# A change to a kernel

A Trainium2 kernel in raw Bass. Each change is traced through the code before it is run; then its result is given, and at the end why.

## The inputs

From the reference program:

~~~python
D_MODEL = 1024
BATCH = 1
SEQ = 1024
DEPTH = 1
CTX_LEN = 256
GRID_W = 64
D_MIX = D_MODEL
MLSTM_HEADS = 4
MLSTM_HEAD_DIM = D_MODEL // 8
D_MLSTM = MLSTM_HEADS * MLSTM_HEAD_DIM
FOURIER_GROUPS = 8
FOURIER_GROUP_DIM = (D_MIX - D_MLSTM) // FOURIER_GROUPS
D_FOURIER = FOURIER_GROUPS * FOURIER_GROUP_DIM
N_DIRS = 2
N_GATE_COLS = N_DIRS * 2 * MLSTM_HEADS
D_IN_PROJ = 4 * D_MLSTM + N_GATE_COLS + D_FOURIER
SPLITS = (2 * D_MLSTM, 3 * D_MLSTM, 4 * D_MLSTM, 4 * D_MLSTM + N_GATE_COLS)
CHUNK = 128
CONV_K = 3
N_EXPERTS = 64
TOP_K = 8
D_EXPERT = D_MODEL // 4
ROUTED_SCALE = 2.5
EXPERT_BLOCK = 128
DEEPNORM_ALPHA = (2.0 * DEPTH) ** 0.25
DEEPNORM_BETA = (8.0 * DEPTH) ** -0.25
LN_EPS = 1e-5
kernel_name = "hybrid_mlstm_fourier_moe_diffusion_block"
_drawn_inputs = setup_inputs
def setup_inputs(seed: int = 0) -> dict:
    key = jax.random.key(seed)
    ks = jax.random.split(key, 24)
    def nrm(k, shape, scale):
        return scale * jax.random.normal(k, shape, jnp.float32)
    f_bias = jnp.linspace(3.0, 6.0, MLSTM_HEADS, dtype=jnp.float32)
    gate_b = jnp.stack([nrm(ks[9], (DEPTH, N_DIRS, MLSTM_HEADS), 0.1),
                        f_bias + nrm(ks[10], (DEPTH, N_DIRS, MLSTM_HEADS), 0.1)], axis=2)
    return {
        "x": nrm(ks[0], (BATCH, SEQ, D_MODEL), 1.0),
        "c": nrm(ks[1], (BATCH, D_MODEL), 1.0),
        "ctx": nrm(ks[2], (BATCH, CTX_LEN, D_MODEL), 1.0),
        "c_ctx": nrm(ks[3], (D_MODEL,), 1.0),
        "w_ada": nrm(ks[4], (DEPTH, D_MODEL, 6 * D_MODEL), 0.5 * D_MODEL ** -0.5),
        "b_ada": nrm(ks[5], (DEPTH, 6 * D_MODEL), 0.02),
        "w_in": nrm(ks[6], (DEPTH, D_MODEL, D_IN_PROJ), D_MODEL ** -0.5),
        "conv_w": nrm(ks[7], (DEPTH, CONV_K, CONV_K, 2 * D_MLSTM), 1.0 / CONV_K),
        "conv_b": nrm(ks[8], (DEPTH, 2 * D_MLSTM), 0.02),
        "gate_b": gate_b,
        "head_g": 1.0 + nrm(ks[11], (DEPTH, D_MLSTM), 0.02),
        "w_out": nrm(ks[12], (DEPTH, D_MIX, D_MODEL), DEEPNORM_BETA * D_MIX ** -0.5),
        "ln1_g": 1.0 + nrm(ks[13], (DEPTH, D_MODEL), 0.02),
        "ln1_b": nrm(ks[14], (DEPTH, D_MODEL), 0.02),
        "w_router": nrm(ks[15], (DEPTH, D_MODEL, N_EXPERTS), D_MODEL ** -0.5),
        "router_bias": nrm(ks[16], (DEPTH, N_EXPERTS), 0.01),
        "w_expert_gu": nrm(ks[17], (DEPTH, N_EXPERTS, D_MODEL, 2 * D_EXPERT), D_MODEL ** -0.5),
        "w_expert_down": nrm(ks[18], (DEPTH, N_EXPERTS, D_EXPERT, D_MODEL), DEEPNORM_BETA * D_EXPERT ** -0.5),
        "w_shared_gu": nrm(ks[19], (DEPTH, D_MODEL, 2 * D_EXPERT), D_MODEL ** -0.5),
        "w_shared_down": nrm(ks[20], (DEPTH, D_EXPERT, D_MODEL), DEEPNORM_BETA * D_EXPERT ** -0.5),
        "ln2_g": 1.0 + nrm(ks[21], (DEPTH, D_MODEL), 0.02),
        "ln2_b": nrm(ks[22], (DEPTH, D_MODEL), 0.02),
    }
def setup_inputs(seed=0):
    import zlib
    import numpy as np
    out = dict(_drawn_inputs(seed))
    spreads = {}
    factors = {'ctx': 7.257,
     'c_ctx': 5.605,
     'conv_b': 8.0,
     'head_g': 33.219,
     'ln2_g': 7.511,
     'ln2_b': 7.771}
    for name, (base, spread) in spreads.items():
        noise = np.random.default_rng([zlib.crc32(name.encode()), seed]).standard_normal(out[name].shape)
        drawn = base * np.exp(spread * noise) if base else spread * noise
        out[name] = __import__('jax').numpy.asarray(drawn.astype(out[name].dtype))
    for name, factor in factors.items():
        out[name] = (out[name] * factor).astype(out[name].dtype)
    return out
~~~

## The kernel

This version passes the check below. Parts that the changes do not touch are left out, as marked.

~~~python
from contextlib import ExitStack
import numpy as np
import concourse.bass as bass
from concourse import mybir
P = 128
D = 1024
KT = D // P
SEQ = 1024
CTX = 256
NTC = CTX // P
NTX = SEQ // P
NT = NTC + NTX
# ... lines 13 to 82 left out
def build(nc, a, out):
    ctx = ExitStack()
    with ctx:
# ... lines 86 to 240 left out
        gcol = sb("gcol", 2)
# ... lines 242 to 257 left out
        def cols(t, o, n):
            return t[:, o:o + n] if isinstance(o, int) else t[:, bass.ds(o, n)]
# ... lines 260 to 299 left out
        S = sem
        @block.sync
        def _(sp):
# ... lines 303 to 393 left out
            def expert_rows(e):
                return slice(e * P, e * P + P) if isinstance(e, int) else bass.ds(e * P, P)
# ... lines 396 to 464 left out
        def _(pool):
            def rstd_of(var_ready, v, col, done):
                pool.wait_ge(*var_ready)
                pool.tensor_scalar(veps[:, col:col + 1], v, EPS, None, ALU.add).then_inc(S("pool_step"), 1)
                n["p"] += 1
                pool.wait_ge(S("pool_step"), n["p"])
                pool.tensor_tensor(rstd[:, col:col + 1], veps[:, col:col + 1], cst[:, C_HALF:C_HALF + 1], ALU.pow).then_inc(S(done), 1)
# ... lines 472 to 537 left out
            def gather(col, p, nth):
                pool.tensor_copy(idxg[:, p:p + 1], idxT[:, col]).then_inc(S("idx_copied"), 1)
# ... lines 540 to 587 left out
        def _(act):
# ... lines 589 to 707 left out
            def shared_hT(j):
                act.wait_ge(S("sht_done"), j + 1)
                if j >= 2:
                    act.wait_ge(S("sdown_done"), j - 1)
                copy(hTLh[:, j % 2], bank(7)[:, 0:2 * P].rearrange("p (k n) -> p k n", k=2)).then_inc(S("s_hT"), 1)
            def shared_y(j):
                act.wait_ge(S("sdown_done"), j + 1)
                if j >= 2:
                    act.wait_ge(S(f"acc_out{j % 2}"), 16 * (j // 2))
                copy(yB[:, j % 2], psY).then_inc(S("sy_act"), 1)
            def t_high(j):
                act.wait_ge(S("mlp_evac"), TT_EVAC_0 + j + 1)
                if j >= 2:
                    act.wait_ge(S("sgu_done"), j - 1)
                copy(thigh[j % 2], tT[:, :, P * j:P * j + P]).then_inc(S("t_high"), 1)
            def w_high(par, chunks):
                for c in chunks:
                    copy(cols(wsplit, (1 - par) * (2 * WE) + 1024 * c, 1024), cols(raw, (1 - par) * WE + 1024 * c, 1024)).then_inc(S("hi_split"), 1)
            act.wait_ge(S("ws_in"), 48)
            act.wait_ge(S("mixt_done"), NTX)
            for c in range(4):
                copy(wsguh[:, 1024 * c:1024 * c + 1024], wsgu[:, 1024 * c:1024 * c + 1024]).then_inc(S("ws_hi"), 1)
            for j in range(NTX - 2):
                t_evac(j)
            t_high(0)
            t_evac(NTX - 2)
            act.wait_ge(S("x1_mv"), NTX)
            t_high(1)
            shared_silu(0)
            t_evac(NTX - 1)
            act.wait_ge(S("routed"), NTX)
            act.activation(sc, bank(2), ACT.Sigmoid).then_inc(S("mlp_evac"), 1)
            t_high(2)
            shared_silu(1)
            act.wait_ge(S("wsd_in"), 16)
            for i in range(2):
                act.wait_ge(S(f"x1_out{i}"), 64)
            for c in range(2):
                copy(wsdh[:, 1024 * c:1024 * c + 1024], wsd[:, 1024 * c:1024 * c + 1024]).then_inc(S("ws_hi"), 1)
            shared_hT(0)
            t_high(3)
            for j in range(2, NTX):
                shared_silu(j)
                shared_hT(j - 1)
                if j < NTX - 1:
                    shared_y(j - 2)
                if j + 2 < NTX:
                    t_high(j + 2)
            act.wait_ge(S("table_ready"), 1)
            act.wait_ge(S("pad_out"), 16)
            act.wait_ge(S("gu_ready"), 1)
            w_high(0, range(2))
            shared_y(NTX - 3)
            shared_hT(NTX - 1)
            w_high(0, range(2, 4))
            shared_y(NTX - 2)
            act.wait_ge(S("dn_ready"), 1)
            w_high(0, range(4, 5))
            shared_y(NTX - 1)
            w_high(0, range(5, 6))
            def x_high(b, p):
                act.wait_ge(S("m_xt"), b + 1)
                if isinstance(b, int) and b == 1:
                    copy(xTh[p], psY).then_inc(S("m_xh"), 1)
                else:
                    copy(xTh[p], psum[:, 0:1024]).then_inc(S("m_xh"), 1)
            def h_high(b):
                act.wait_ge(S("m_ht"), b + 1)
                copy(hTh, bank(7)[:, 0:2 * P]).then_inc(S("m_hh"), 1)
            def y_evac(b, p):
                act.wait_ge(S("block_done"), b + 2)
                act.wait_ge(S(f"added{p}"), 8 * (b - p) + 16)
                copy(yB[:, p], psY).then_inc(S("m_y"), 1)
            def silu(b, p):
                act.wait_ge(S("m_gu"), b + 1)
                act.activation(sg[:, p], bank(3 + p)[:, 0:DE], ACT.Silu).then_inc(S("m_sg"), 1)
            act.sem_inc(S("m_y"), 1)
            x_high(0, 0)
            x_high(1, 1)
            act.wait_ge(S("gu_ready"), 2)
# ... lines 788 to 797 stand in the diff
                else:
                    with act.If_ne(act.to_reg(here[0]), 0):
                        act.wait_ge(S("dn_ready"), here[1] + 2)
                        act.sem_inc(S("passed"), 1)
                        w_high(1 - (here[1] & 1), range(4, 6))
                first, par1 = following[0], 1 - (following[1] & 1)
                with act.If_ne(act.to_reg(first), 0):
                    act.wait_ge(S("gu_ready"), following[1] + 2)
                    act.sem_inc(S("passed"), 1)
                    w_high(par1, range(2))
                silu(b, p)
                with act.If_ne(act.to_reg(first), 0):
                    w_high(par1, range(2, 4))
            def word(b):
                return word_of(act, b)
            step(1, 1, None, fields(word(1)))
            act.wait_ge(S("table_ready"), 2)
            for i in range(2):
                act.wait_ge(S(f"acc_out{i}"), 64)
            rest = act.value_load(pairs_rest[0:1, 0:1], min_val=NE // 2 - 1, max_val=MAXB // 2 - 1)
            with act.Fori(0, rest) as i:
                one, two, three = pair_of(act, i)[0:3]
                step(2 * i + 2, 0, one, two)
                step(2 * i + 3, 1, two, three)
            h_high(2 * rest + 1)
            act.wait_ge(S("added0"), 16 * rest + 16)
            act.wait_ge(S("z_ready"), 1)
            copy(zh[0], z_full[0]).then_inc(S("z_high"), 1)
            act.wait_ge(S("block_done"), 2 * rest + 3)
            act.wait_ge(S("z_ready"), 2)
            copy(zh[1], z_full[1]).then_inc(S("z_high"), 1)
            for j in range(NTX):
                y = YBANKS[j % 3]
                act.wait_ge(S("y_acc"), j + 1)
                act.activation(squares[j % 2], y, ACT.Copy, accum_out=ysum[:, j:j + 1]).then_inc(S("y_step"), 1)
                act.wait_ge(S("y_step"), 2 * j + 1)
                act.activation(ymean[:, j:j + 1], ysum[:, j:j + 1], ACT.Copy, scale=-1.0 / D).then_inc(S("y_step"), 1)
                act.wait_ge(S("y_step"), 2 * j + 2)
                act.activation(squares[j % 2], y, ACT.Square, bias=ymean[:, j:j + 1], accum_out=yvar[:, j:j + 1]).then_inc(S("y_mv"), 1)
        @block.tensor
        def _(pe):
            mm = pe.matmul
            pe.wait_ge(S("sil_ready"), 1)
            for m in range(2):
                for kc in range(8):
                    if kc % 4 == 0:
                        pe.wait_ge(S(f"ada_in{2 * m + kc // 4}"), 16)
                    for h in range(2):
                        ins = mm(bank(4 + 2 * m + h)[0:2, :], silc[:, 2 * kc:2 * kc + 2], ada[m][:, kc, 512 * h:512 * h + 512], start=(kc == 0), stop=(kc == 7))
                ins.then_inc(S("ada_mm"), 1)
            def modulation_columns():
                pe.wait_ge(S("front_dve"), 2)
                for v in range(2):
                    for k in range(8):
                        o = 16 * v + 2 * k
                        ins = pe.transpose(bank(4)[:, o:o + 2], rows01[v][:, k::8], cst[0:2, C_ID:C_ID + 2])
                ins.then_inc(S("ada_mm"), 1)
            def tokens_evacuated(q):
                if q < 8:
                    return S("uT_act"), q + 1
                return (S("uT_dve"), (q - 8) // 2 + 1) if q % 2 else (S("uT_act"), 8 + (q - 8) // 2 + 1)
            pe.wait_ge(S("const_in"), 16)
            for g, (t0, nt) in enumerate(GROUPS):
                pe.wait_ge(S("xn_ready"), t0 + nt)
                for k in range(8):
                    q = 8 * g + k
                    if q == 4:
                        modulation_columns()
                    if q >= 4:
                        pe.wait_ge(*tokens_evacuated(q - 4))
                    for i in range(nt):
                        ins = pe.transpose(bank(q % 4)[:, P * i:P * i + P], xin[t0 + i][:, k::8], ident)
                    ins.then_inc(S("tr_done"), 1)
            pe.wait_ge(S("uT_act"), 16)
            pe.wait_ge(S("uT_dve"), 8)
            pe.wait_ge(S("wf_in"), 16)
            pe.wait_ge(S("front_dve"), MOD_READY_0 + 1)
            for i in range(8):
                c, h = i // 2, i % 2
                if i >= 2:
# ... lines 878 to 1123 left out
            mm(below, lt_r, mkv, start=True, stop=True)
            for i in range(NTX - 1):
                mm(below[:, i + 1:], ones_r, mkv[:, i].unsqueeze(1).to_broadcast([P, NTX - 1 - i, NE]), start=False, stop=True, skip_group_check=True)
            pe.wait_ge(S("mask_sum"), 1)
            mm(bank(1)[:, 0:NE], ones_r, mask_sum, start=True, stop=True).then_inc(S("route_mm"), 1)
            shared_turn(1)
            shared_down(0)
            shared_gu(3)
            shared_turn(2)
            shared_down(1)
            shared_gu(4)
            shared_turn(3)
            pe.wait_ge(S("route_step"), EB_READY)
            mm(bank(1)[0:1, 0:P], ebc, ident, start=True, stop=True)
            mm(bank(1)[0:1, P:2 * P], xid, ident, start=True, stop=True).then_inc(S("route_mm"), 1)
            slots_of(0)
            shared_down(2)
            for j in (5, 6):
                shared_gu(j)
                shared_turn(j - 1)
                slots_of(2 * j - 9)
                slots_of(2 * j - 8)
                shared_down(j - 2)
            shared_gu(7)
            for j in (5, 6, 7):
                slots_of(j)
            shared_turn(6)
            shared_down(5)
            shared_turn(7)
            shared_down(6)
            shared_down(7)
            def x_transposes(b, p, landed):
                pe.wait_ge(S(f"gathered{p}"), landed)
                if not isinstance(b, int):
                    pe.wait_ge(S("m_xb"), b)
                elif b == 1:
                    pe.wait_ge(S("sy_act"), NTX)
                elif b > 1:
                    pe.wait_ge(S("m_xb"), b)
                for k in range(8):
                    ins = pe.transpose(bank(5 + k // 4 if isinstance(b, int) and b == 1 else k // 4)[:, P * (k % 4):P * (k % 4) + P], xg[:, p, 0:D][:, k::8], ident)
                ins.then_inc(S("m_xt"), 1)
            def part(par, low, o):
                return cols(wsplit, (1 - par) * (2 * WE) + (WE * low + o), 512)
            def gate_up(b, p, par, e):
                pe.wait_ge(S("m_xb"), b + 1)
                for k in range(8):
                    if k % 2 == 0:
                        pe.wait_ge(S("lo_split"), 6 * e + (k // 2 + 1))
                    xk, xl = (x[:, P * k:P * k + P] for x in (xTh[p], xTl[p]))
                    mm(bank(3 + p), xk, part(par, 0, 512 * k), start=(k == 0), stop=False)
                    mm(bank(3 + p), xk, part(par, 1, 512 * k), start=False, stop=False)
                    ins = mm(bank(3 + p), xl, part(par, 0, 512 * k), start=False, stop=(k == 7))
                ins.then_inc(S("m_gu"), 1)
            def h_transposes(b, p):
                pe.wait_ge(S("m_hx"), b + 1)
                for k in range(2):
                    ins = pe.transpose(bank(7)[:, P * k:P * k + P], hx[:, p, k::2], ident)
                ins.then_inc(S("m_ht"), 1)
            def down(b, par, e, first=5):
                pe.wait_ge(S("m_hT"), b + 1)
                if first == 5:
                    pe.wait_ge(S("m_y"), b + 1)
                else:
                    pe.wait_ge(S("m_xb"), b + 2)
                pe.wait_ge(S("lo_split"), 6 * e + 6)
                for h in range(2):
                    for k in range(2):
                        hk, hl = (x[:, P * k:P * k + P] for x in (hTh, hTl))
                        o = 4096 + 1024 * k + 512 * h
                        mm(bank(first + h), hk, part(par, 0, o), start=(k == 0), stop=False)
                        mm(bank(first + h), hk, part(par, 1, o), start=False, stop=False)
                        ins = mm(bank(first + h), hl, part(par, 0, o), start=False, stop=(k == 1))
                ins.then_inc(S("block_done"), 1)
            def word(b):
                return word_of(pe, b)
            pe.wait_ge(S("table_ready"), 1)
            pe.sem_inc(S("block_done"), 1)
            x_transposes(0, 0, 16)
            x_transposes(1, 1, 16)
# ... lines 1204 to 1211 stand in the diff
            pe.wait_ge(S("table_ready"), 2)
            rest = pe.value_load(pairs_rest[0:1, 0:1], min_val=NE // 2 - 1, max_val=MAXB // 2 - 1)
            with pe.Fori(0, rest) as i:
                (_, o1), (_, o2), (_, o3) = pair_of(pe, i)[0:3]
                step(2 * i + 2, 0, 16 * i + 32, o1, o2)
                step(2 * i + 3, 1, 16 * i + 48, o2, o3)
            h_transposes(2 * rest + 1, 1)
            w0 = word(2 * rest + 1)
            down(2 * rest + 1, w0 & 1, w0 & 63, 0)
            def result(j):
                return [YBANKS[j % 3][:, 512 * h:512 * h + 512] for h in range(2)]
            def add_first(j):
                by_pe = j % 2 == 1
                if j >= 3:
                    pe.wait_ge(S("y_used"), j - 2)
                pe.wait_ge(S("z_split"), 1)
                if by_pe:
                    if j < 6:
                        pe.wait_ge(S("rows2_in"), 128)
                    else:
                        pe.wait_ge(S("tail_in"), 48)
                for h, y in enumerate(result(j)):
                    o = slice(512 * h, 512 * h + 512)
                    if by_pe:
                        mm(y, alphaI, x1_in[j][:, o], start=True, stop=False)
                    mm(y, hot[:, 0, j], zh[0][:, o], start=not by_pe, stop=False)
                    mm(y, hot[:, 0, j], zl[0][:, o], start=False, stop=False)
            def add_rest(j):
                pe.wait_ge(S("prepared"), 2)
                pe.wait_ge(S("z_split"), 2)
                for h, y in enumerate(result(j)):
                    o = slice(512 * h, 512 * h + 512)
                    mm(y, hot[:, 1, j], zh[1][:, o], start=False, stop=False)
                    mm(y, hot[:, 1, j], zl[1][:, o], start=False, stop=False)
                pe.wait_ge(S("y_ready"), j + 1)
                for h, y in enumerate(result(j)):
                    ins = mm(y, ident, yres[j][:, 512 * h:512 * h + 512], start=False, stop=True)
                ins.then_inc(S("y_acc"), 1)
            add_first(0)
            add_first(1)
            pe.wait_ge(S("z_ready"), 2)
            add_first(2)
            for j in range(NTX):
                if j >= 3:
                    add_first(j)
                add_rest(j)
        @block.vector
        def _(dve):
            n = {"c": 0}
            def link(ins):
                n["c"] += 1
                ins.then_inc(S("dve_step"), 1)
                dve.wait_ge(S("dve_step"), n["c"])
            tt, ts, stt = dve.tensor_tensor, dve.tensor_scalar, dve.scalar_tensor_tensor
            def moments(x, o, done, st=stats):
                dve.bn_stats(st[:, 0:6], x[:, 0:512])
                link(dve.bn_stats(st[:, 6:12], x[:, 512:1024]))
                dve.bn_aggr(o, st[:, 0:12]).then_inc(S(done), 1)
            def norm(t):
                dve.wait_ge(S("rstd_ready"), t + 1)
                ts(xin[t], xin[t], mv[:, 2 * t:2 * t + 1], rstd[:, t:t + 1], ALU.subtract, ALU.mult).then_inc(S("xn_ready"), 1)
            def u_evac(g):
                t0, nt = GROUPS[g]
                w = 0 if g else 1
                for k in range(1, 8, 2):
                    dve.wait_ge(S("tr_done"), 8 * g + k + 1)
                    ts(uT[:, k, P * t0:P * (t0 + nt)], bank((8 * g + k) % 4)[:, 0:P * nt], modc[:, 16 + 2 * k + w:17 + 2 * k + w],
                       modc[:, 2 * k + w:2 * k + w + 1], ALU.mult, ALU.add).then_inc(S("uT_dve"), 1)
            def measure(t):
                dve.wait_ge(S(f"tile_in{XG[t]}"), 16 * XG.count(XG[t]))
                moments(xin[t], mv[:, 2 * t:2 * t + 2], "mv_ready", hst if t % 2 else stats)
            def modulation_rows(v):
                dve.wait_ge(S("b_in"), 32)
                dve.wait_ge(S("ada_mm"), v + 1)
                for h in range(2):
                    r01 = rows01[v][:, 512 * h:512 * h + 512]
                    ins = stt(r01, r01, float(v), bank(4 + 2 * v + h)[0:2, :], ALU.add, ALU.add)
                ins.then_inc(S("front_dve"), 1)
            for t in range(NT - 2):
                measure(t)
# ... lines 1292 to 1629 left out
            link(ts(filled, nfill, cst[:, C_P:C_P + 1], None, ALU.is_le))
            link(dve.tensor_reduce(xid, filled, AX, ALU.add))
            ts(xid, xid, float(NE - 1), None, ALU.min).then_inc(S("route_step"), 1)
            rest_, pairs_, experts_ = (pairs_rest[:, i:i + 1] for i in range(3))
            link(ts(rest_, bend[0:1, NE - 1:NE], 1.0, None, ALU.add))
            link(ts(rest_, rest_, 1, None, ALU.arith_shift_right))
            link(ts(rest_, rest_, -1.0, None, ALU.add))
            link(ts(experts_, nfill[0:1, NE - 1:NE], 0.0, None, ALU.add))
            link(ts(pairs_, nfill[0:1, NE - 1:NE], 1.0, None, ALU.add))
            link(ts(pairs_, pairs_, 1, None, ALU.arith_shift_right))
            expert, first, ordinal, more_come = trows
            def table_experts():
                dve.wait_ge(S("route_mm"), POS_DONE_0 + 2)
                dve.tensor_copy(tbl[:, T_X:T_X + P], bank(1)[0:1, P:2 * P])
                link(dve.tensor_copy(expert, bank(1)[0:1, 0:P]))
                link(tt(first[:, 1:P], expert[:, 1:P], expert[:, 0:P - 1], ALU.not_equal))
                link(dve.memset(first[:, 0:1], 1.0))
            def table_words():
                link(dve.tensor_tensor_scan(ordinal, first, zrow[0:1, :], 0.0, ALU.add, ALU.add))
                link(ts(more_come, ordinal, nfill[0:1, NE - 1:NE], None, ALU.is_lt))
                link(tt(first, first, more_come, ALU.mult))
                link(stt(more_come, first, 64.0, ordinal, ALU.mult, ALU.add))
                link(stt(more_come, expert, 128.0, more_come, ALU.mult, ALU.add))
                link(ts(tbl[:, T_WORD:T_WORD + P], more_come, -1.0, None, ALU.add))
                link(dve.memset(tbl[:, P:P + 2], 0))
            def table_pairs():
                half = P // 2
                pair = more_come[:, 0:half]
                one = slice(1, P, 2)
                link(stt(pair, first[:, one], 64.0, ordinal[:, one], ALU.mult, ALU.add))
                link(stt(pair, ordinal[:, one], -512.0, pair, ALU.mult, ALU.add))
                for row, weight in ((first, 128.0), (ordinal, -512.0)):
                    link(stt(pair[:, 0:half - 1], row[:, 2:P:2], weight, pair[:, 0:half - 1], ALU.mult, ALU.add))
                    link(stt(pair[:, 0:half - 1], row[:, 3:P:2], 2.0 * abs(weight), pair[:, 0:half - 1], ALU.mult, ALU.add))
                link(stt(pair[:, 0:half - 1], expert[:, 3:P:2], 2048.0, pair[:, 0:half - 1], ALU.mult, ALU.add))
                link(stt(pair[:, 0:half - 2], expert[:, 4:P:2], 131072.0, pair[:, 0:half - 2], ALU.mult, ALU.add))
                link(ts(tbl[:, T_PAIR:T_PAIR + half], pair, -1.0, None, ALU.add))
                dve.sem_inc(S("table_ready"), 1)
            def onehots(j):
                if j >= NOH:
                    dve.wait_ge(S("onehot_used"), j - NOH + 1)
                tt(oneP[:, j % NOH], iota.unsqueeze(1).to_broadcast([P, TOPK, P]),
                   p8[:, TOPK * j:TOPK * j + TOPK].unsqueeze(2).to_broadcast([P, TOPK, P]), ALU.is_equal)
                for k in range(TOPK):
                    q = TOPK * j + k
                    ins = ts(oneB[:, j % NOH, k], iota, b8[:, q:q + 1], cst[:, C_TOK + q:C_TOK + q + 1], ALU.is_equal, ALU.mult)
                ins.then_inc(S("onehot_ready"), 1)
            t_split(4)
            onehots(0)
            shared(3)
            shared_low(2)
            t_split(5)
            onehots(1)
            table_experts()
            onehots(2)
            shared(4)
            shared_low(3)
            t_split(6)
            onehots(3)
            table_words()
            onehots(4)
            shared(5)
            shared_low(4)
            t_split(7)
            onehots(5)
            onehots(6)
            shared(6)
            shared_low(5)
            onehots(7)
            dve.wait_ge(S("onehot_used"), NTX)
            link(ts(Ttmp, bank(2)[:, 0:P], 0.0, float(SEQ + 1), ALU.is_equal, ALU.mult))
            link(dve.memset(idxT[:, P:P + 3], SEQ))
            stt(idxT[:, 0:P], bank(2)[:, 0:P], -1.0, Ttmp, ALU.add, ALU.add).then_inc(S("route_step"), 1)
            dve.wait_ge(S("route_step"), IDX_READY)
            dve.sem_inc(S("table_ready"), 1)
            shared(7)
            shared_low(6)
            table_pairs()
            shared_low(7)
            def word(b):
# ... lines 1710 to 1715 stand in the diff
                else:
                    tt(xTl[p], psum[:, 0:1024], xTh[p].bitcast(F32), ALU.subtract).then_inc(S("m_xb"), 1)
            def h_low(b):
                dve.wait_ge(S("m_hh"), b + 1)
                tt(hTl, bank(7)[:, 0:2 * P], hTh.bitcast(F32), ALU.subtract).then_inc(S("m_hT"), 1)
            def w_low(e, par, chunks):
                for c in chunks:
                    dve.wait_ge(S("hi_split"), 6 * e + (c + 1))
                    high = cols(wsplit, (1 - par) * (2 * WE) + 1024 * c, 1024).bitcast(F32)
                    tt(cols(wsplit, (1 - par) * (2 * WE) + (WE + 1024 * c), 1024), cols(raw, (1 - par) * WE + 1024 * c, 1024), high,
                       ALU.subtract).then_inc(S("lo_split"), 1)
            def h_rows(b, p):
                dve.wait_ge(S("m_xb"), b + 1)
                dve.wait_ge(S("m_sg"), b + 1)
                stt(hx[:, p], bank(3 + p)[:, DE:2 * DE], gcol[:, p:p + 1], sg[:, p], ALU.mult, ALU.mult).then_inc(S("m_hx"), 1)
            w_low(0, 0, range(4))
            dve.wait_ge(S("sdown_done"), NTX)
            w_low(0, 0, range(4, 6))
            x_low(0, 0, (word(0) >> 7) & 63)
            x_low(1, 1, (word(1) >> 7) & 63)
# ... lines 1736 to 1743 stand in the diff
                    with dve.If_ne(dve.to_reg(here[0]), 0):
# ... lines 1745 to 1754 stand in the diff
            with dve.Fori(0, rest) as i:
                one, two, three, col3, col4 = pair_of(dve, i)
                step(2 * i + 2, 0, one, two, col3)
                step(2 * i + 3, 1, two, three, col4)
            h_low(2 * rest + 1)
            dve.wait_ge(S("tail_in"), 16)
            dve.wait_ge(S("block_done"), 2 * rest + 2)
            tt(z_full[0], psY, g2B, ALU.mult).then_inc(S("z_ready"), 1)
            link(ts(alphaI, ident, ALPHA, None, ALU.mult))
            link(dve.tensor_copy(den[:, 0:1], idxT[:, bass.ds(2 * rest, 1)]))
            for j in range(NTX):
                ins = ts(hot[:, 0, j], iota, den[:, 0:1], -float(P * j), ALU.subtract, ALU.is_equal)
            link(ins)
            def z_low(b):
                dve.wait_ge(S("z_high"), b + 1)
                tt(zl[b], z_full[b], zh[b].bitcast(F32), ALU.subtract).then_inc(S("z_split"), 1)
            def finish(i):
                y = YBANKS[i % 3]
                dve.wait_ge(S("y_mv"), NTX + i + 1)
                stt(yres[i], y, ymean[:, i:i + 1], lg2, ALU.add, ALU.mult).then_inc(S("y_used"), 1)
                dve.wait_ge(S("y_used"), i + 1)
                dve.wait_ge(S("y_rstd"), NTX + i + 1)
                stt(yres[i], yres[i], rstd[:, i:i + 1], lb2, ALU.mult, ALU.add).then_inc(S("out_ready"), 1)
            z_low(0)
            dve.wait_ge(S("block_done"), 2 * rest + 3)
            tt(z_full[1], psum[:, 0:1024], g2B, ALU.mult).then_inc(S("z_ready"), 1)
            z_low(1)
            for j in range(NTX):
                y = yres[j]
                dve.wait_ge(S(f"tile_in{YG[j]}"), 32 + 16 * YG.count(YG[j]))
                if j % 2:
                    tt(y, y, g2B, ALU.mult).then_inc(S("y_ready"), 1)
                else:
                    link(tt(y, y, g2B, ALU.mult))
                    if j == 0:
                        dve.wait_ge(S("rows2_in"), 128)
                    if j == 6:
                        dve.wait_ge(S("tail_in"), 48)
                    stt(y, x1_in[j], ALPHA, y, ALU.mult, ALU.add).then_inc(S("y_ready"), 1)
                if j >= 2:
                    finish(j - 2)
            finish(NTX - 2)
            finish(NTX - 1)
def kernel(**inputs):
    import concourse.bacc as bacc
    from concourse.bass_utils import run_bass_kernel_spmd
    def flat(name):
        return np.asarray(inputs[name])
    const, dft = constant_tiles()
    w_in = flat("w_in")[0]
    cc = np.stack([flat("c")[0], flat("c_ctx")], axis=-1).reshape(P, 16)
    gate_b = flat("gate_b")[0]
    arrays = {
        "toks": np.concatenate([flat("ctx")[0], flat("x")[0]], axis=0),
        "cc": cc,
        "const": const,
        "dft": dft,
        "w_ada": flat("w_ada")[0],
        "b_ada": flat("b_ada"),
        "w_qk": w_in[:, 0:2 * DM],
        "w_vog": w_in[:, 2 * DM:4 * DM + 16],
        "w_f": w_in[:, 4 * DM + 16:],
        "conv_wt": flat("conv_w")[0].reshape(9, 8, P).transpose(2, 1, 0).reshape(P, 72),
        "conv_bt": flat("conv_b")[0].reshape(8, P).T,
        "gate_bt": np.pad(gate_b.transpose(0, 2, 1), ((0, 0), (0, 28), (0, 0))).reshape(64, 2)[0:RP],
        "head_g": flat("head_g"),
        "w_out": flat("w_out")[0],
        "ln1_g": flat("ln1_g"), "ln1_b": flat("ln1_b"), "ln2_g": flat("ln2_g"), "ln2_b": flat("ln2_b"),
        "w_router": flat("w_router")[0],
        "router_bias": flat("router_bias"),
        "w_gu": flat("w_expert_gu")[0].reshape(NE * P, 8 * 2 * DE),
        "w_dn": flat("w_expert_down")[0].reshape(NE * P, 2 * D),
        "w_shared_gu": flat("w_shared_gu")[0],
        "w_shared_down": flat("w_shared_down")[0],
    }
    nc = bacc.Bacc("TRN2", target_bir_lowering=False, num_devices=1)
    feed, aps = {}, {}
    for name, v in arrays.items():
        v = np.ascontiguousarray(v)
        feed[f"in_{name}"] = v
# ... lines 1835 to 1839 left out
~~~

## The check

Each version is built for the chip and then run in the instruction-level simulator with its race detector on. The run must end, and the outputs must be finite and agree with the reference within bounds. A version can fail by a data race, a semaphore race, a deadlock, NaN or inf, wrong values, a read of memory that it has not written, or a refusal by the build. The simulator fills memory that was never written with NaN and refuses most reads of bytes that still belong to an earlier tile.

## Change 1, to the kernel above

~~~diff
--- before.py
+++ after.py
@@ -788,10 +788,10 @@
             w_high(1, range(4))
             silu(0, 0)
             def step(b, p, here, following):
-                h_high(b - 1)
                 if here is not None:
                     y_evac(b - 2, p)
                 x_high(b + 1, 1 - p)
+                h_high(b - 1)
                 if here is None:
                     act.wait_ge(S("dn_ready"), 2)
                     w_high(1, range(4, 6))
@@ -1204,8 +1204,8 @@
             gate_up(0, 0, 0, 0)
             pe.wait_ge(S("sy_act"), NTX)
             def step(b, p, landed, o0, o1):
+                x_transposes(b + 1, 1 - p, landed)
                 h_transposes(b - 1, 1 - p)
-                x_transposes(b + 1, 1 - p, landed)
                 gate_up(b, p, o1 & 1, o1)
                 down(b - 1, o0 & 1, o0)
             step(1, 1, 32, word(0) & 63, word(1) & 63)
@@ -1710,6 +1710,8 @@
                 return word_of(dve, b)
             def x_low(b, p, col):
                 dve.wait_ge(S("m_xh"), b + 1)
+                if not isinstance(b, int) or b > 1:
+                    dve.wait_ge(S("m_hx"), b - 1)
                 dve.tensor_copy(gcol[:, p:p + 1], xg[:, p, D:XW][:, bass.ds(col, 1)])
                 if isinstance(b, int) and b == 1:
                     tt(xTl[p], psY, xTh[p].bitcast(F32), ALU.subtract).then_inc(S("m_xb"), 1)
@@ -1736,8 +1738,8 @@
             w_low(1, 1, range(4))
             h_rows(0, 0)
             def step(b, p, here, following, col):
+                x_low(b + 1, 1 - p, col)
                 h_low(b - 1)
-                x_low(b + 1, 1 - p, col)
                 if here is None:
                     w_low(1, 1, range(4, 6))
                 else:
@@ -1745,10 +1747,10 @@
                         w_low(here[1] + 1, 1 - (here[1] & 1), range(4, 6))
                 first, e1, par1 = following[0], following[1] + 1, 1 - (following[1] & 1)
                 with dve.If_ne(dve.to_reg(first), 0):
-                    w_low(e1, par1, range(2))
+                    w_low(e1, par1, range(1))
                 h_rows(b, p)
                 with dve.If_ne(dve.to_reg(first), 0):
-                    w_low(e1, par1, range(2, 4))
+                    w_low(e1, par1, range(1, 4))
             step(1, 1, None, fields(word(1)), (word(2) >> 7) & 63)
             dve.wait_ge(S("table_ready"), 2)
             rest = dve.value_load(pairs_rest[0:1, 0:1], min_val=NE // 2 - 1, max_val=MAXB // 2 - 1)
~~~

### Trace

1. Hunks in order.
 - ACT `step`: `h_high(b - 1)` moves behind `y_evac(b - 2, p)` and `x_high(b + 1, 1 - p)`. It touches bank 7, hTh, psY, yB, banks 0-1, xTh, and m_ht, m_hh, m_xt, m_xh, m_y.
 - PE `step`: `x_transposes(b + 1)` goes ahead of `h_transposes(b - 1)`. It touches banks 0-1 and 7, m_xt, m_ht.
 - DVE `x_low`: gains `wait_ge(S("m_hx"), b - 1)` for b non-int or above 1; guards gcol.
 - DVE `step`: `x_low(b + 1)` goes ahead of `h_low(b - 1)`.
 - DVE `step`: `w_low` is split 1+3 around `h_rows` in place of 2+2; lo_split.

2. ACT, hunk 1. Does y_evac lose an order that h_high's `m_ht` wait supplied? y_evac(b-2) waits `block_done >= b`. block_done starts with one `sem_inc`, and down(0..b-2) adds b-1, making exactly b. At step 3 that is 3 = 1 + down(0) + down(1). So psY is complete. The yB wait on `added{p}` is its own line and is unchanged.

3. Does x_high(b+1) overwrite xTh[1-p] too early? Its readers are gate_up(b-1) and x_low(b-1). It waits `m_xt >= b+2`, raised by the last transpose of x_transposes(b+1), issued after gate_up(b-1) on PE. The Trainium skill (TensorE) states that MATMULs complete in program order, and a transpose is a MATMUL. At b=1, x_high(2) needs m_xt 3, which follows gate_up(0). x_low(b-1) is covered because that x_transposes waited `m_xb >= b+1`.

4. h_high(b-1) overwrites hTh, read by down(b-2) and h_low(b-2). It still waits `m_ht >= b`, from h_transposes(b-1), behind down(b-2), which itself waited `m_hT >= b-1`. The later position only delays it.

5. PE, hunk 2. x_transposes(b+1) no longer inherits `m_hx >= b`. Which of its targets needed that? It writes banks 0-1 for b+1 >= 2; their readers end with x_low(b), and `m_xb >= b+1` covers them. In step 1, x_transposes(2) waits m_xb 2, so x_low(0) and x_low(1) are done. Bank 7 and bank 3+p are the ones m_hx protected: h_transposes keeps its own wait and still precedes gate_up(b), so gate_up's overwrite of bank 3+p follows h_rows(b-2). silu's sg[:, p] follows gate_up, so it is covered as well.

6. DVE gcol. x_low(b+1) writes gcol[:, 1-p], which h_rows(b-1) reads. Formerly h_low's `m_hh >= b` implied m_hx >= b. Now the inserted wait, with argument b+1, asks m_hx >= b, meaning h_rows(0..b-1). At x_low(2): 1. At x_low(3): 2. In the loop b is not an int, so the first test enables the wait. x_low(0) and x_low(1) have no earlier gcol reader among the blocks. The count is exact.

7. xTl[1-p]: x_low waits `m_xh`, which follows m_xt and hence gate_up(b-1). For hx, h_rows(b) overwrites what h_transposes(b-2) read; h_low(b-1) with `m_hh >= b` still precedes it in the step. hTl follows m_hh, behind down(b-2).

8. Cycle? Step b: x_transposes(b+1) needs m_xb b+1, from step b-1, and the gather. x_high(b+1) needs that and, through y_evac(b-2, p) ahead of it, down(b-2), which is already issued on PE, and the `added{p}` count. x_low(b+1) needs m_xh and h_rows(b-1), from step b-1. Then h_transposes, h_high and h_low run in chain, then gate_up(b), silu(b), h_rows(b). All three queues use the same order. The pool's gather waits are left out; nothing printed ties a gather to m_ht, m_hh or m_hT.

9. Weights. ACT's w_high calls still follow x_high, y_evac and h_high, so gate_up(b-1) and down(b-2) are done before their regions are rewritten. For w_low, chunk order stays 0, then 1-3, then 4-5 next step, so `lo_split` totals agree. h_rows(b) now precedes chunk 1, but it needs only silu(b), whose gate_up(b) uses chunks split in earlier steps. ACT's hi_split does not wait on lo_split directly in printed lines; through gate_up(b-1) and down(b-2) it waits for chunks split in earlier steps. No cycle arises.

10. Ends. After the last step, h_transposes(2*rest+1), h_high and h_low run as before, and `down(..., 0)` waits `m_xb >= 2*rest+3`, met by x_low(2*rest+2). Banks 0-1 are free then.

11. No operand, shape or total changes. The riskiest access is the earlier gcol write, and `dve.wait_ge(S("m_hx"), b - 1)` closes it. The remaining doubt is the unseen pool code. The forecast is a pass.

Verdict before the run: it passes the check (chance of passing: 92 in 100).

### Result

The version passed the check.

## Why change 1 passed

A near version failed with a data race:

~~~text
RaceCondition: Single-core race (core 0)
WRITE(gcol) without proper synchronization with prior op READ(gcol) which is DVE instruction #872, but this WRITE is only synchronized with DVE instructions through #867.
[cut]
~~~

From that version to this one:

~~~diff
--- before.py
+++ after.py
@@ -1711,4 +1711,6 @@
             def x_low(b, p, col):
                 dve.wait_ge(S("m_xh"), b + 1)
+                if not isinstance(b, int) or b > 1:
+                    dve.wait_ge(S("m_hx"), b - 1)
                 dve.tensor_copy(gcol[:, p:p + 1], xg[:, p, D:XW][:, bass.ds(col, 1)])
                 if isinstance(b, int) and b == 1:
~~~

The weak place is `gcol`. `h_rows(b - 1)` reads `gcol[:, 1-p]`, and `x_low(b + 1, 1 - p, col)` overwrites that column. Before the change, `h_low(b - 1)` stood first; its `m_hh >= b` implied `m_hx >= b` through `m_ht`, since `h_transposes(b - 1)` waits for `m_hx`. With `x_low` first, its `m_xh` wait leads back only to `x_transposes(b + 1)` and older work, which no longer waits for `h_rows(b - 1)`.

The inserted `dve.wait_ge(S("m_hx"), b - 1)` restores the order. Called with block b+1 it asks for b, which `h_rows(0)` to `h_rows(b - 1)` supply; for `x_low(2)` in step 1 that is 1. Blocks 0 and 1 need none.

The near version lacks just those two lines. Its message reports `WRITE(gcol)` against a `READ(gcol)` by DVE #872, synchronised only through #867: likely the `tensor_copy` in `x_low` against the `stt` in `h_rows`, though the message does not name the writer. The deciding rule behind the message: a later DVE write needs a wait or an explicit drain that covers an earlier DVE read of the same bytes. The Trainium skill (VectorE) reports stale same-engine read-after-write, not this write-after-read order; harm on the chip is not run.

The trace in hindsight. The forecast was right, for the right cause. Step 6 decided it: the shifted argument makes the guard ask `m_hx >= b`, and the near version's message confirms `gcol` as the exposed buffer. Recounted: `block_done` reaches 1 + (b-1) = b in step 2; `m_xt` 3 at `x_high(2)` in step 3; `m_xb >= 2*rest+3` is met by `x_low(2*rest+2)` in step 10.

Step 8 set aside the pool's left-out gather waits, and step 9 spoke only of printed lines for `hi_split`. The pass settles both for the simulator, with no deadlock or race; it settles nothing about the chip.

To carry over. When a reorder moves a buffer's overwrite ahead of a call whose wait implied that an earlier read on the same engine had finished, find that implied order and check that an explicit wait, with its count worked out at the call's shifted argument, replaces it.
